# A change to a kernel

A Trainium2 kernel in Tile for eight cores. Each change is traced through the code before it is run; then its result is given, and at the end why.

## The inputs

From the reference program:

~~~python
D_MODEL = 2048
BATCH = 1
SEQ = 256
DEPTH = 2
CTX_LEN = 256
GRID_W = 64
Q_BLOCK = 128
ROPE_THETA = 10000.0
EPS = 1e-6
GQA_HEADS = 8
GQA_KV_HEADS = 2
GQA_GROUP = GQA_HEADS // GQA_KV_HEADS
GQA_HEAD_DIM = 128
GQA_WIDTH = GQA_HEADS * GQA_HEAD_DIM
MLA_HEADS = 8
MLA_NOPE_DIM = 128
MLA_ROPE_DIM = 64
MLA_QK_DIM = MLA_NOPE_DIM + MLA_ROPE_DIM
MLA_V_DIM = 128
MLA_Q_RANK = 512
MLA_KV_RANK = 512
MLA_WIDTH = MLA_HEADS * MLA_V_DIM
D_MIX = GQA_WIDTH + MLA_WIDTH
IN_SIZES = (GQA_WIDTH, GQA_KV_HEADS * GQA_HEAD_DIM, GQA_KV_HEADS * GQA_HEAD_DIM, GQA_WIDTH,
            MLA_Q_RANK, MLA_KV_RANK, MLA_ROPE_DIM, MLA_WIDTH)
D_IN = GQA_WIDTH + 2 * GQA_KV_HEADS * GQA_HEAD_DIM + GQA_WIDTH + MLA_Q_RANK + MLA_KV_RANK + MLA_ROPE_DIM + MLA_WIDTH
kernel_name = "hybrid_gqa_mla_prefix_dit"
_drawn_inputs = setup_float32
def setup_float32(seed: int = 0) -> dict:
    key = jax.random.key(0)
    ks = jax.random.split(key, 16)
    f = jnp.float32
    nrm = lambda k, shape, s: jax.random.normal(k, shape, f) * s
    return {
        "x": nrm(ks[0], (BATCH, SEQ, D_MODEL), 1.0),
        "c": nrm(ks[1], (BATCH, D_MODEL), 1.0),
        "ctx": nrm(ks[2], (BATCH, CTX_LEN, D_MODEL), 1.0),
        "c_ctx": nrm(ks[3], (D_MODEL,), 1.0),
        "w_ada": nrm(ks[4], (DEPTH, D_MODEL, 3 * D_MODEL), 0.5 * D_MODEL ** -0.5),
        "b_ada": nrm(ks[5], (DEPTH, 3 * D_MODEL), 0.01),
        "norm_g": 1.0 + nrm(ks[6], (DEPTH, D_MODEL), 0.02),
        "w_in": nrm(ks[7], (DEPTH, D_MODEL, D_IN), D_MODEL ** -0.5),
        "q_gain": 1.0 + nrm(ks[8], (DEPTH, GQA_HEAD_DIM), 0.02),
        "k_gain": 1.0 + nrm(ks[9], (DEPTH, GQA_HEAD_DIM), 0.02),
        "cq_gain": 1.0 + nrm(ks[10], (DEPTH, MLA_Q_RANK), 0.02),
        "ckv_gain": 1.0 + nrm(ks[11], (DEPTH, MLA_KV_RANK), 0.02),
        "w_uq": nrm(ks[12], (DEPTH, MLA_Q_RANK, MLA_HEADS * MLA_QK_DIM), MLA_Q_RANK ** -0.5),
        "w_ukv": nrm(ks[13], (DEPTH, MLA_KV_RANK, MLA_HEADS * (MLA_NOPE_DIM + MLA_V_DIM)), MLA_KV_RANK ** -0.5),
        "w_out": nrm(ks[14], (DEPTH, D_MIX, D_MODEL), D_MIX ** -0.5),
        "final_g": 1.0 + nrm(ks[15], (D_MODEL,), 0.02),
    }
def setup_float32(seed=0):
    import zlib
    import numpy as np
    out = dict(_drawn_inputs(seed))
    spreads = {}
    factors = {'ctx': 3.851,
     'b_ada': 8.0,
     'norm_g': 8.0,
     'q_gain': 8.0,
     'k_gain': 8.0,
     'cq_gain': 8.0,
     'ckv_gain': 8.0,
     'w_uq': 3.664,
     'final_g': 2.746}
    for name, (base, spread) in spreads.items():
        noise = np.random.default_rng([zlib.crc32(name.encode()), seed]).standard_normal(out[name].shape)
        drawn = base * np.exp(spread * noise) if base else spread * noise
        out[name] = __import__('jax').numpy.asarray(drawn.astype(out[name].dtype))
    for name, factor in factors.items():
        out[name] = (out[name] * factor).astype(out[name].dtype)
    return out
def setup_inputs():
    return {k: jnp.asarray(v).astype(jnp.bfloat16) for k, v in setup_float32(0).items()}
~~~

## The kernel

This version passes the check below. Parts that the changes do not touch are left out, as marked.

~~~python
from contextlib import ExitStack
import numpy as np
import concourse.bass as bass
from concourse import mybir
F32 = mybir.dt.float32
F32R = mybir.dt.float32r
F16 = mybir.dt.float16
BF16 = mybir.dt.bfloat16
AF = mybir.ActivationFunctionType
ALU = mybir.AluOpType
AX = mybir.AxisListType
D = 2048
EPS = 1e-6
KT = D // 128
GRID_W = 64
OFF_Q, OFF_KV, OFF_G, OFF_C, OFF_KR, OFF_M = 0, 1024, 1536, 2560, 3584, 3648
def input_shard_spec():
    return {}
def _rope_tables(rot_dim, n=256):
    rows = n // GRID_W
    row = np.repeat(np.arange(rows, dtype=np.float64), GRID_W)
    col = np.tile(np.arange(GRID_W, dtype=np.float64), rows)
    nf = rot_dim // 4
    inv = 10000.0 ** (-np.arange(nf, dtype=np.float64) / nf)
    ang = np.concatenate([row[:, None] * inv[None], col[:, None] * inv[None]], axis=-1)
    cos, sin = np.cos(ang).T, np.sin(ang).T
    return (
        np.concatenate([cos, cos], 0).astype(np.float32),
        np.concatenate([-sin, sin], 0).astype(np.float32),
    )
def _swap(n):
    m = np.zeros((n, n), np.float32)
    h = n // 2
    for i in range(n):
        m[i, (i + h) % n] = 1.0
    return m
def kernel(tc, ins, outs):
    nc = tc.nc
    out = outs[0]
    V, S, PE, G = nc.vector, nc.scalar, nc.tensor, nc.gpsimd
    pid = nc.partition_id()
    half = pid // 4
    with ExitStack() as es:
# ... lines 44 to 50 left out
        pat = es.enter_context(tc.psum_pool(name="pat", bufs=2))
        pbs = es.enter_context(tc.psum_pool(name="pbs", bufs=1))
        def mmp(shape, name="mm"):
            return pmm.tile(shape, F32, name=name, tag="mm")
        def ssp(shape, name="ss"):
            return pss.tile(shape, F32, name=name, tag="ss")
        def atp(shape, name="at"):
            return pat.tile(shape, F32, name=name, tag="at")
        ada_all = [big.tile([128, 8, 8], F32, name=f"ada_all{l}") for l in range(2)]
        c_all = big.tile([128, 8, 2, 512], F16, name="c_all")
        cs_all = big.tile([8, 512], F32R, name="cs_all")
        kv_all = big.tile([128, 8, 2, 320], F16, name="kv_all")
        y_all = [[big.tile([128, 8, 256], F16, name=f"y_all{j}{hd}") for hd in range(2)] for j in range(2)]
        h_full = big.tile([128, 2, 16, 256], F16, name="h_full")
        x_all = [h_full[:, j, :, :].rearrange("p (r b) f -> p r (b f)", b=2) for j in range(2)]
        xs_all = [big.tile([8, 256], F32R, name=f"xs_all{j}") for j in range(2)]
        f_all = [y_all[0][t][:] for t in range(2)]
        fs_all = [big.tile([128, 8, 1], F32, name=f"fs_all{t}") for t in range(2)]
# ... lines 69 to 73 left out
        def send(pairs):
            sem = next(sems)
            tot = 0
            for dst, src, pat_ in pairs:
                tot += cc.remote_dma_broadcast_einops(dst, src, remote_sem=sem, repeat=pat_)
            cc.wait_inc(sem, tot, acquire=[d for d, _, _ in pairs])
        ET = mybir.EngineType
        ms = tc.manual_schedule(engines={ET.PE, ET.Activation, ET.DVE})
        ms.__enter__()
        c_sb = const.tile([128, 2, 16], BF16, name="c_sb")
        S.dma_start(out=c_sb[:, 0, :], in_=ins["c_ctx"][:].rearrange("(p k) -> p k", k=16))
        S.dma_start(out=c_sb[:, 1, :], in_=ins["c"][0, :].rearrange("(p k) -> p k", k=16))
# ... lines 86 to 96 left out
        def compact(tab):
            t3 = tab.reshape(tab.shape[0], GRID_W and 4, GRID_W)
            h = tab.shape[0] // 2
            nf = h // 2
            r, c = np.ones((tab.shape[0], 4), np.float32), np.ones((tab.shape[0], GRID_W), np.float32)
            for o in (0, h):
                r[o:o + nf] = t3[o:o + nf, :, 0]
                c[o + nf:o + h] = t3[o + nf:o + h, 0, :]
            return np.concatenate([r, c], 1)
        def packed(parts, name, eng):
# ... lines 107 to 112 left out
            t = const.tile(list(arr.shape), F32, name=name)
# ... lines 114 to 119 left out
        row1 = const.tile([20, 128], BF16, name="row1")
        row2 = const.tile([9, 256], BF16, name="row2")
        x_t = [big.tile([128, D], BF16, name=f"x_t{t}", tag=f"x_t{t}") for t in range(4)]
        def load_x(t):
            src = ins["ctx"][0, t * 128:(t + 1) * 128, :] if t < 2 else ins["x"][0, (t - 2) * 128:(t - 1) * 128, :]
            nc.sync.dma_start(out=x_t[t][:], in_=src)
        load_x(0)
        identf, flag_, sel_, *ctabs = packed([np.eye(128), flags, selc] + [compact(t_) for t_ in (c128, s128, c64, s64)], "pack0", S)
        S.dma_start(out=row2[0:6, :], in_=ins["b_ada"][:, :].rearrange("l (s c) -> (l s) c", s=3)[:, bass.ds(pid * 256, 256)])
        S.dma_start(out=row2[6:8, :], in_=ins["norm_g"][:, bass.ds(pid * 256, 256)])
        S.dma_start(out=row2[8:9, :], in_=ins["final_g"][bass.ds(pid * 256, 256)].rearrange("(o d) -> o d", o=1))
        G.dma_start(out=row1[0:2, :], in_=ins["q_gain"][:, :])
        G.dma_start(out=row1[2:4, :], in_=ins["k_gain"][:, :])
        G.dma_start(out=row1[4:12, :], in_=ins["cq_gain"][:, :].rearrange("l (k d) -> (l k) d", d=128))
        G.dma_start(out=row1[12:20, :], in_=ins["ckv_gain"][:, :].rearrange("l (k d) -> (l k) d", d=128))
        S.preload_act_table_set("natural_log_exp_and_others")
        gates = {"src": None}
        def gate(t):
            if gates["src"] is not None:
                G.tensor_copy(t[0:1, 0, 0:1], gates["src"])
            return t
        def load_ada(l, which, ws):
            wa = ins["w_ada"][l, :, :].rearrange("(p k) (s c) -> p k s c", k=16, s=3)
            for s in which:
                if s == 2:
                    ws[s] = []
                    for hh in range(2):
                        t = gate(big.tile([128, 8, 256], BF16, name=f"wgate{l}{hh}", tag=f"x_t{2 + hh}"))
                        nc.sync.dma_start(out=t[:], in_=wa[:, hh * 8:(hh + 1) * 8, s, bass.ds(pid * 256, 256)])
                        ws[s].append(t)
                    continue
                t = gate(wpool.tile([128, 16, 256], BF16, name=f"wada{s}_{l}", tag=f"wada{s}"))
                nc.sync.dma_start(out=t[:], in_=wa[:, :, s, bass.ds(pid * 256, 256)])
                ws[s] = t
            return ws
        def load_win(l, names, d):
            wr = ins["w_in"][l, :, :].rearrange("(k p) n -> p k n", p=128)
            shapes = {
                "c": (OFF_C + pid * 128, 128),
                "kv": (OFF_KV + (pid % 4) * 128, 128),
                "kr": (OFF_KR, 64),
                "q": (OFF_Q + pid * 128, 128),
                "g": (OFF_G + pid * 128, 128),
                "m": (OFF_M + pid * 128, 128),
            }
            for nm in names:
                off, n = shapes[nm]
                t = gate(wpool.tile([128, 16, n], BF16, name=f"w{nm}{l}", tag=f"w{nm}"))
                nc.sync.dma_start(out=t[:], in_=wr[:, :, bass.ds(off, n)] if nm != "kr" else wr[:, :, off:off + n])
                d[nm] = t
            return d
        def load_mla(l):
            a = gate(wpool.tile([128, 4, 192], BF16, name=f"wuq{l}", tag="wuq"))
            nc.sync.dma_start(out=a[:], in_=ins["w_uq"][l, :, :].rearrange("(k p) n -> p k n", p=128)[:, :, bass.ds(pid * 192, 192)])
            b = gate(wpool.tile([128, 4, 256], BF16, name=f"wukv{l}", tag="wukv"))
            nc.sync.dma_start(out=b[:], in_=ins["w_ukv"][l, :, :].rearrange("(k p) n -> p k n", p=128)[:, :, bass.ds(pid * 256, 256)])
            return a, b
        def load_wout(l):
            ts = []
            for hd in range(2):
                t = gate(big.tile([128, 8, 256], BF16, name=f"wout{l}{hd}", tag=f"x_t{hd}"))
                nc.sync.dma_start(out=t[:], in_=ins["w_out"][l, hd * 1024:(hd + 1) * 1024, :].rearrange("(k p) n -> p k n", p=128)[:, :, bass.ds(pid * 256, 256)])
                ts.append(t)
            return ts
        wada0 = load_ada(0, (1,), {})
        load_ada(0, (0,), wada0)
        ident = const.tile([128, 128], BF16, name="ident")
        V.tensor_copy(ident[:], identf)
        ident16 = const.tile([128, 128], F16, name="ident16")
        V.tensor_copy(ident16[:], identf)
        onesb = const.tile([128, 128], BF16, name="onesb")
        V.memset(onesb[:], 1.0)
        onesf = const.tile([128, 128], F32, name="onesf")
        V.memset(onesf[:], 1.0)
        onesr = const.tile([128, 128], F32R, name="onesr")
        V.tensor_copy(onesr[:], onesf[:])
        onesD = const.tile([8, 128], F32R, name="onesD")
        V.tensor_scalar(onesD[:], onesf[0:8, :], 1.0 / D, None, op0=ALU.mult)
        sel = const.tile([8, 2, 128], F32R, name="selr")
        G.tensor_copy(sel[:], sel_[0:8, :].rearrange("p (s o) -> p s o", o=1).to_broadcast([8, 2, 128]))
        swap = const.tile([128, 128], F32, name="swap")
        swap64t = const.tile([64, 64], F32, name="swap64")
# ... lines 202 to 206 left out
        for i_, n_ in enumerate((128, 128, 64, 64)):
            t = const.tile([n_, 256], F32, name=f"tab{i_}")
# ... lines 209 to 214 left out
        epst = const.tile([128, 1], F32, name="epst")
# ... lines 216 to 219 left out
        sil = const.tile([128, 3, 32], F32, name="sil")
# ... lines 221 to 225 left out
        sce = const.tile([128, 16, 2, 2], F16, name="sce")
# ... lines 227 to 229 left out
        col2 = const.tile([128, 2, 9], F32, name="col2")
        def col2_mm():
            colp = atp([128, 64], "colp")
            for b in range(2):
                PE.matmul(colp[:, b * 9:(b + 1) * 9], row2[:, b * 128:(b + 1) * 128], ident[0:9, 0:9], start=True, stop=True)
            V.tensor_copy(col2[:], colp[:, 0:18].rearrange("p (b n) -> p b n", b=2))
            V.tensor_scalar(col2[:, :, 1:6:3], col2[:, :, 1:6:3], 1.0, None, op0=ALU.add)
        sce_t = {"t": sce}
        gbc = const.tile([128, 2, 256], F32, name="gbc")
        def bcast(i, col):
            gbp = atp([128, 256], "gbp")
            for b in range(2):
                dgg = wk.tile([128, 128], F32R, name="dgg", tag="f1kr", bufs=2)
                V.tensor_scalar(dgg[:], identf, col(b), None, op0=ALU.mult)
                PE.matmul(gbp[:, b * 128:(b + 1) * 128], onesr[:], dgg[:], start=True, stop=True)
            V.tensor_copy(gbc[:, i, :], gbp[:])
        def ada_part(s, ws):
            return ada_part2(ada_part1(s, ws, atp([128, 2, 4], "adap")))
        def ada_part1(s, ws, ps):
            for b in range(2):
                for k in range(16):
                    w_ = ws[s][:, k, :] if s < 2 else ws[s][k // 8][:, k % 8, :]
                    PE.matmul(ps[:, b, :], w_[:, b * 128:(b + 1) * 128], sce_t["t"][:, k, :, :].rearrange("p h j -> p (h j)"), start=(k == 0), stop=(k == 15))
            return ps
        def ada_part2(ps):
            sb = sm.tile([128, 2, 4], F32, name="adas", tag="adas")
            V.tensor_copy(sb[:], ps[:])
            return sb
        s_own = [None, None]
        def ada_sc(l, ws, pss_=None):
            msg = msg0 if l == 0 else const.tile([128, 2, 2, 2], F32, name=f"ada_msg{l}")
            for s, o in ((0, 1), (1, 0)):
                p = ada_part(s, ws) if pss_ is None else pss_[s]
                for b in range(2):
                    V.scalar_tensor_tensor(msg[:, b, o, :], p[:, b, 0:2], col2[:, b, l * 3 + s:l * 3 + s + 1], p[:, b, 2:4], op0=ALU.add, op1=ALU.add)
                    if s == 1:
                        V.tensor_scalar(msg[:, b, o, :], msg[:, b, o, :], col2[:, b, 6 + l:7 + l], None, op0=ALU.mult)
            s_own[l] = msg
            send([(ada_all[l][:], msg[:].rearrange("p b s j -> p (b s j)"), "R p f -> S p R f")])
        def ada_gate(l, ps):
            t = const.tile([128, 2, 2], F32, name=f"gate{l}")
            p = ada_part2(ps)
            for b in range(2):
                V.scalar_tensor_tensor(t[:, b, :], p[:, b, 0:2], col2[:, b, l * 3 + 2:l * 3 + 3], p[:, b, 2:4], op0=ALU.add, op1=ALU.add)
            return t
        msg0 = const.tile([128, 2, 2, 2], F32, name="ada_msg0")
        s_own[0] = msg0
        gates["src"] = None
        xo = big.tile([128, 4, 256], BF16, name="xo")
        def aview(l):
            return ada_all[l][:].rearrange("p r (b s j) -> p (r b) s j", b=2, s=2)
        def shift_cols(l, late=None):
            t = const.tile([128, 16, 2, 2], F16, name=f"shf{l}")
            if late is not None:
                S.copy(t[0:1, 0, 0, 0:1], late)
            a = aview(l)[:, :, 1, :]
            S.copy(t[:, :, 0, :], a)
            V.tensor_tensor(t[:, :, 1, :], a, t[:, :, 0, :], op=ALU.subtract)
            return t
        def rstd_into(r, ps, scale=1.0, pw=-0.5):
            S.activation(r, ps, AF.Ln, scale=scale, bias=epst[:])
            S.activation(r, r, AF.Exp, scale=pw)
        rbc = big.tile([128, 2, 256], F32, name="rbc")
        rflat = rbc[:].rearrange("p j f -> p (j f)")
        xlo = big.tile([128, 2, 16, 256], BF16, name="xlo", tag="xlo")
        h16 = xlo[:].bitcast(F16)
        def xt(t, eng):
            j, tt = t // 2, t % 2
            for k4 in range(4):
                ps = (mmp if k4 % 2 else ssp)([128, 4, 128], "xtp")
                for kk in range(4):
                    k = k4 * 4 + kk
                    PE.matmul(ps[:, kk, :], x_t[t][:, k * 128:(k + 1) * 128], ident[:], start=True, stop=True)
                dst = xlo[:, j, k4 * 4:k4 * 4 + 4, tt * 128:(tt + 1) * 128]
                (S.copy if eng[k4] == "S" else V.tensor_copy)(dst, ps[:])
        ssq = const.tile([128, 4], F32, name="ssq")
        ssqs = [ssq[:, t:t + 1] for t in range(4)]
        def rows_stat(t):
            junk = y_all[t // 2][t % 2][:].rearrange("p k f -> p (k f)")
            S.activation(junk, x_t[t][:], AF.Square, accum_out=ssqs[t])
# ... lines 310 to 313 left out
        ada_sc(0, wada0)
        gates["src"] = s_own[0][0:1, 1, 0, 1:2]
        wada1 = {}
        win0 = load_win(0, ("c", "q", "kv", "kr"), {})
        krtab = np.zeros((64, 8, 2, 64), np.float32)
        krtab[:, 0:4, 0] = 1.0
# ... lines 320 to 322 left out
        krt = const.tile([64, 2, 64], F32, name="krt")
        nc.sync.dma_start(out=krt[:], in_=nc.inline_tensor(krtab, name="krtab_d")[:, bass.ds(pid, 1), :, :].squeeze(1))
        load_win(0, ("g",), win0)
        gates["src"] = None
        load_ada(1, (1, 0), wada1)
        a0 = aview(0)
        asp = const.tile([128, 4, 16, 2], F32, name="asp")
# ... lines 330 to 333 left out
        def hk(E, k):
            for s_, dst in ((2, lambda k: h_full[:, :, k, :]), (3, hlo)):
                for j in range(2):
                    o, i, c_ = dst(k)[:, j, :], xlo[:, j, k, :], asp[:, s_, k, j:j + 1]
                    if E is S:
                        S.activation(o, i, AF.Copy, scale=c_)
                    else:
                        E.tensor_scalar(o, i, c_, None, op0=ALU.mult)
        hls = {}
        def hlo(k):
            i = k // 4
            if i not in hls:
                hls[i] = big.tile([128, 2, 4, 256], F16, name=f"hl{i}", tag=f"x_t{i}")
            return hls[i][:, :, k % 4, :]
        def h16k(E, k):
            for j in range(2):
                o, i, c_ = h16[:, j, k, :], xlo[:, j, k, :], a0[:, k, 0, j:j + 1]
                if E is S:
                    S.activation(o, i, AF.Copy, scale=c_)
                else:
                    E.tensor_scalar(o, i, c_, None, op0=ALU.mult)
        def rstd_dg(ts):
            for t in ts:
                dg = wk.tile([128, 128], F32, name="dg", tag="f1k", bufs=4)
                V.tensor_scalar(dg[:], identf, ssqs[t], None, op0=ALU.mult)
                dgs[t] = dg
        def rstd_mm(ts):
            if "rp" not in hold:
                hold["rp"] = atp([128, 512], "rxp")
            for t in ts:
                PE.matmul(hold["rp"][:, t * 128:(t + 1) * 128], onesf[:], dgs[t][:], start=True, stop=True)
        dgs = {}
        hold = {}
        flag = const.tile([128, 3], F32, name="flag")
        G.tensor_copy(flag[:], flag_.rearrange("p (r f) -> p r f", f=3)[:, bass.ds(pid, 1), :].squeeze(1))
        kg = const.tile([128, 2], F32, name="kg")
        cose = const.tile([128, 256], F32, name="cose")
        G.tensor_scalar(cose[:], cos128, 1.0, flag[:, 2:3], op0=ALU.subtract, op1=ALU.mult)
        col1 = const.tile([128, 24], F32, name="col1")
        def col1_mm():
            colq = atp([128, 24], "colq")
            PE.matmul(colq[:, 0:20], row1[:], ident[0:20, 0:20], start=True, stop=True)
            V.tensor_copy(col1[:, 0:20], colq[:, 0:20])
            PE.matmul(colq[:, 20:24], swap128, col1[:, 0:4], start=True, stop=True)
            V.tensor_copy(col1[:, 20:24], colq[:, 20:24])
            V.tensor_scalar(kg[:], col1[:, 2:4], 1.0, flag[:, 1:2], op0=ALU.subtract, op1=ALU.mult)
            V.tensor_scalar(kg[:], kg[:], 1.0, None, op0=ALU.add)
        def make_tabs(l):
            qt = const.tile([128, 2, 256], F32, name=f"qtab{l}", tag="qtab")
            kt = const.tile([128, 2, 256], F32, name=f"ktab{l}", tag="ktab")
            cg = const.tile([128, 1], F32, name=f"cgain{l}")
            V.tensor_copy(cg[:], col1[:, bass.ds(pid + half * 4 + (4 + 4 * l), 1)])
            E = G if l == 0 else V
            E.tensor_scalar(kt[:, 0, :], cose[:], 1.0, kg[:, l:l + 1], op0=ALU.add, op1=ALU.mult)
            E.tensor_scalar(kt[:, 1, :], sin128, flag[:, 2:3], col1[:, 22 + l:23 + l], op0=ALU.mult, op1=ALU.mult)
            E.tensor_scalar(qt[:, 0, :], cos128, col1[:, l:l + 1], None, op0=ALU.mult)
            E.tensor_scalar(qt[:, 1, :], sin128, col1[:, 20 + l:21 + l], None, op0=ALU.mult)
            return qt, kt, cg
        swr = const.tile([128, 128], F32R, name="swr")
        G.tensor_copy(swr[:], swap128)
        kvm = const.tile([128, 2, 320], F16, name="kvm")
        G.memset(kvm[64:128, :, 256:320], 0.0)
        def biases(bsum, win, shf, pb, names):
            ids = []
            for nm in names:
                i = ("c", "kv", "kr", "q", "g", "m").index(nm)
                ids.append(i)
                m = 64 if nm == "kr" else 128
                for k in range(KT):
                    PE.matmul(pb[:m, i, :], win[nm][:, k, :m], shf[:, k, :, :].rearrange("p h j -> p (h j)"), start=(k == 0), stop=(k == KT - 1))
            for m, lo_, hi_ in ((128, 0, 2), (64, 2, 3), (128, 3, 6)):
                g_ = [i for i in ids if lo_ <= i < hi_]
                if not g_:
                    continue
                lo_, hi_ = g_[0], g_[-1] + 1
                braw = sm.tile([128, 6, 4], F32, name="braw", tag="braw", bufs=2)
                V.tensor_copy(braw[:m, lo_:hi_, :], pb[:m, lo_:hi_, :])
                V.tensor_tensor(bsum[:m, lo_:hi_, :], braw[:m, lo_:hi_, 0:2], braw[:m, lo_:hi_, 2:4], op=ALU.add)
        win1 = {}
        bsum0 = const.tile([128, 6, 2], F32, name="bsum0")
        bsum1 = const.tile([128, 6, 2], F32, name="bsum1")
        xT = big.tile([128, 2, 512], F32, name="xT")
        xn = big.tile([128, 2, 256], F32, name="xn")
        def jv(ap):
            return ap.rearrange("p (j f) -> p j f", f=256)
# ... lines 419 to 422 left out
        class Layer:
            def __init__(L, l, win, bsum, tabs):
                L.l, L.win, L.bsum = l, win, bsum
                L.qtab, L.ktab, L.cgain = tabs
                L.lo = 0 if l == 0 else 256
                L.nq = 512 - L.lo
                L.hl = l == 0
                L.nhl = 2 if L.hl else 1
                L.tok_q = lambda h, k: h[:, l:2, k, :]
                L.cm = wk.tile([128, 2, 512], F16, name="cm", tag="cm")
                L.gs = {}
                L.PT = {}
                L.ym = [[wk.tile([128, 256], F16, name=f"ym{j}{hd}", tag=f"ym{j}{hd}") for hd in range(2)] for j in range(2)]
            def buf(L, i):
                if L.hl:
                    return h_full[:].bitcast(F32).rearrange("p j k f -> p (j k f)")[:, i * 512:(i + 1) * 512]
                if "scr" not in hold:
                    hold["scr"] = big.tile([128, 8, 512], F32, name="scr", tag="xlo")
                return hold["scr"][:, i, :]
            def gemm(L, ps, nm, tok, src, ks=range(KT), first=True, last=True):
                m = 64 if nm == "kr" else 128
                for k in ks:
                    PE.matmul(ps, L.win[nm][:, k, :m], tok(src, k), start=(first and k == 0), stop=(last and k == KT - 1))
            def gate_mm(L, nm, ks):
                if nm not in L.gs:
                    L.gs[nm] = (mmp if nm == "m" else ssp)([128, 512], "gp")
                L.gemm(jv(L.gs[nm][:, :L.nq]), nm, L.tok_q, h16 if L.hl else h_full, ks)
            def gate_pre(L, nm, b0):
                V.tensor_tensor(L.buf(b0)[:, L.lo:], L.gs[nm][:, :L.nq], rflat[:, L.lo:], op=ALU.mult)
            def gate_neg(L, nm="gm"):
                if "nb" not in L.__dict__:
                    L.nb = sm.tile([128, 2, 2], F32, name="gnb", tag="gnb", bufs=1)
                for n_ in nm:
                    i = "gm".index(n_)
                    V.tensor_scalar(L.nb[:, i, :], L.bsum[:, 4 + i, :], -1.0, None, op0=ALU.mult)
            def gate_act1(L, nm, b0, b1):
                gu, ge = L.buf(b0), L.buf(b1)
                for j in range(L.l, 2):
                    js = slice(j * 256, (j + 1) * 256)
                    S.activation(ge[:, js], gu[:, js], AF.Exp, scale=-1.0, bias=L.nb[:, "gm".index(nm), j:j + 1])
            def gate_act2(L, nm, b0, b1):
                ge = L.buf(b1)
                S.activation(ge[:, L.lo:], ge[:, L.lo:], AF.Ln, bias=onesf[:, 0:1])
                S.activation(ge[:, L.lo:], ge[:, L.lo:], AF.Exp, scale=-1.0)
            def gate_fin(L, nm, b0, b1):
                t = wk.tile([128, 512], F16, name="gs" + nm, tag="gs" + nm)
                for j in range(L.l, 2):
                    js = slice(j * 256, (j + 1) * 256)
                    V.scalar_tensor_tensor(t[:, js], L.buf(b0)[:, js], L.bsum[:, 4 + "gm".index(nm), j:j + 1], L.buf(b1)[:, js], op0=ALU.add, op1=ALU.mult)
                L.gs[nm] = t
            def c_pre(L):
                L.U = wk.tile([128, 512], F32, name="U", tag="f2k", bufs=4)
                L.csq = wk.tile([128, 512], F32R, name="csq", tag="f2k", bufs=4)
                L.bcg = sm.tile([128, 2], F32, name="bcg", tag="bcg", bufs=1)
                V.tensor_scalar(L.bcg[:], L.bsum[:, 0, :], L.cgain[:], None, op0=ALU.mult)
            def c_evacj(L, j):
                js = slice(j * 256, (j + 1) * 256)
                V.tensor_tensor(L.U[:, js], L.cp[:, js], rflat[:, js], op=ALU.mult)
                S.activation(L.cm[:, 0, js], L.U[:, js], AF.Identity, scale=L.cgain[:], bias=L.bcg[:, j:j + 1])
            def c_sq(L):
                for j in range(2):
                    js = slice(j * 256, (j + 1) * 256)
                    S.activation(L.csq[:, js], L.U[:, js], AF.Square, bias=L.bsum[:, 0, j:j + 1])
            def c_lo(L):
                for j in range(2):
                    js = slice(j * 256, (j + 1) * 256)
                    lo_ = wk.tile([128, 256], F32, name="clo", tag="f1k", bufs=4)
                    V.tensor_scalar(lo_[:], L.U[:, js], L.cgain[:], L.bcg[:, j:j + 1], op0=ALU.mult, op1=ALU.add)
                    V.tensor_tensor(L.cm[:, 1, js], lo_[:], L.cm[:, 0, js], op=ALU.subtract)
            def c_evac1(L):
                L.c_pre()
                V.tensor_tensor(L.U[:], L.cp[:], rflat, op=ALU.mult)
                for j in range(2):
                    js = slice(j * 256, (j + 1) * 256)
                    S.activation(L.cm[:, 0, js], L.U[:, js], AF.Identity, scale=L.cgain[:], bias=L.bcg[:, j:j + 1])
                L.c_sq()
                L.c_lo()
            def c_send(L):
                csp = atp([128, 512], "csp") if L.hl else pbs.tile([128, 512], F32, name="csp", tag="pb")
                PE.matmul(csp[0:1, :], onesr[:, 0:1], L.csq[:], start=True, stop=True)
                csr = wk.tile([1, 512], F32R, name="csr", tag="f2k", bufs=4)
                S.copy(csr[:], csp[0:1, :])
                send([
                    (c_all[:, :, 0:L.nhl, :], L.cm[:, 0:L.nhl, :], "R p h f -> S p R h f"),
                    (cs_all[:], csr[:], "R p f -> S (R p) f"),
                ])
            def kv_evac1(L):
                ku = L.ku = wk.tile([128, 256], F32 if L.hl else F32R, name="ku", tag="f1k" if L.hl else "f1kr", bufs=4 if L.hl else 2)
                V.tensor_tensor(ku[:], L.kvp[:], rbc[:, bass.ds(half, 1), :].squeeze(1), op=ALU.mult)
                V.tensor_scalar(ku[:], ku[:], L.bsum[:, 1, bass.ds(half, 1)], None, op0=ALU.add)
                L.ksq = wk.tile([128, 256], F32R, name="ksq", tag="f1kr", bufs=2)
                S.activation(L.ksq[:], ku[:], AF.Square)
                kru = L.kru = wk.tile([128, 64], F32, name="kru", tag="kru")
                V.tensor_tensor(kru[:64, :], L.krp[:64, :], rflat[:64, bass.ds(pid * 64, 64)], op=ALU.mult)
                V.tensor_scalar(kru[:64, :], kru[:64, :], L.bsum[:64, 2, bass.ds(half, 1)], None, op0=ALU.add)
            def kv_mid(L):
                L.kst = atp([128, 256], "kst")
                PE.matmul(L.kst[:], onesr[:], L.ksq[:], start=True, stop=True)
                L.krot = atp([128, 320], "krot")
                PE.matmul(L.krot[:, 0:256], swap128 if L.hl else swr[:], L.ku[:], start=True, stop=True)
                PE.matmul(L.krot[:64, 256:320], swap64, L.kru[:64, :], start=True, stop=True)
            def kv_evac2(L):
                ku, kru = L.ku, L.kru
                krs = wk.tile([128, 256], F32, name="krs", tag="f1k", bufs=4)
                rstd_into(krs[:], L.kst[:], scale=1.0 / 128, pw=flag[:, 0:1])
                V.tensor_tensor(ku[:], ku[:], L.ktab[:, 0, :], op=ALU.mult)
                kt2 = wk.tile([128, 256], F32, name="kt2", tag="f1k", bufs=4)
                V.tensor_tensor(kt2[:], L.krot[:, 0:256], L.ktab[:, 1, :], op=ALU.mult)
                V.tensor_tensor(ku[:], ku[:], kt2[:], op=ALU.add)
                krt2 = wk.tile([128, 64], F32, name="krt2", tag="krt2")
                V.tensor_tensor(kru[:64, :], kru[:64, :], krt[:, 0, :], op=ALU.mult)
                V.tensor_tensor(krt2[:64, :], L.krot[:64, 256:320], krt[:, 1, :], op=ALU.mult)
                if L.hl:
                    V.tensor_tensor(ku[:], ku[:], krs[:], op=ALU.mult)
                    S.copy(kvm[:, 0, 0:256], ku[:])
                    V.tensor_tensor(kru[:64, :], kru[:64, :], krt2[:64, :], op=ALU.add)
                    S.copy(kvm[:64, 0, 256:320], kru[:64, :])
                    V.tensor_tensor(kvm[:, 1, 0:256], ku[:], kvm[:, 0, 0:256], op=ALU.subtract)
                    V.tensor_tensor(kvm[:64, 1, 256:320], kru[:64, :], kvm[:64, 0, 256:320], op=ALU.subtract)
                else:
                    V.tensor_tensor(kvm[:64, 0, 256:320], kru[:64, :], krt2[:64, :], op=ALU.add)
                    V.tensor_tensor(kvm[:, 0, 0:256], ku[:], krs[:], op=ALU.mult)
                send([(kv_all[:, :, 0:L.nhl, :], kvm[:, 0:L.nhl, :], "R p h f -> S p R h f")])
            def q_evac1(L):
                lo = L.lo
                L.qu = L.buf(0)
                qu = L.qu
                V.tensor_tensor(qu[:, lo:], L.qp[:, :L.nq], rflat[:, lo:], op=ALU.mult)
                for j in range(L.l, 2):
                    V.tensor_scalar(qu[:, j * 256:(j + 1) * 256], qu[:, j * 256:(j + 1) * 256], L.bsum[:, 3, j:j + 1], None, op0=ALU.add)
                L.qsq = wk.tile([128, 512], F32R, name="qsq", tag="f2k", bufs=4)
                S.activation(L.qsq[:, lo:], qu[:, lo:], AF.Square)
                L.qT = wk.tile([128, 2, 512], F16, name="qT", tag="qT")
                if L.hl:
                    S.activation(L.qT[:, 0, 0:256], qu[:, 0:256], AF.Copy, scale=col1[:, 0:1])
                    V.scalar_tensor_tensor(L.qT[:, 1, 0:256], qu[:, 0:256], col1[:, 0:1], L.qT[:, 0, 0:256], op0=ALU.mult, op1=ALU.subtract)
            def q_mid(L):
                L.stp = atp([128, 4, 2], "stp")
                for t in range(L.lo // 128, 4):
                    PE.matmul(L.stp[:, t, :], L.qsq[:, t * 128:(t + 1) * 128], onesr[:, 0:2], start=True, stop=True)
                L.qrot = atp([128, 256], "rot")
                PE.matmul(L.qrot[:], swap128, L.qu[:, 256:512], start=True, stop=True)
            def q_evac2(L):
                t0 = L.lo // 128
                L.sq = sm.tile([128, 4, 1], F32, name="sq", tag="sq", bufs=1)
                S.activation(L.sq[:, t0:, :], L.stp[:, t0:, 0:1], AF.Ln, scale=1.0 / 128, bias=epst[:])
                S.activation(L.sq[:, t0:, :], L.sq[:, t0:, :], AF.Exp, scale=-0.5)
                L.rope(L.qT[:, :, 256:512], L.qu[:, 256:512], L.qrot[:], 128, L.qtab[:, 0, :], L.qtab[:, 1, :])
                V.tensor_scalar(L.sq[:, t0:, :], L.sq[:, t0:, :], 128 ** -0.5, None, op0=ALU.mult)
            def rope(L, dst, src, rp, n, cosT, sinT):
                t2 = wk.tile([128, 256], F32, name="rt2", tag="f1k", bufs=4)
                V.tensor_tensor(src, src, cosT, op=ALU.mult)
                V.tensor_tensor(t2[:n, :], rp, sinT, op=ALU.mult)
                if L.hl:
                    V.tensor_tensor(t2[:n, :], src, t2[:n, :], op=ALU.add)
                    S.copy(dst[:, 0, :], t2[:n, :])
                    V.tensor_tensor(dst[:, 1, :], t2[:n, :], dst[:, 0, :], op=ALU.subtract)
                else:
                    V.tensor_tensor(dst[:, 0, :], src, t2[:n, :], op=ALU.add)
            def stats(L):
                rkp = atp([128, 512], "rkp")
                PE.matmul(rkp[:], sel[:, 1, :], cs_all[:], start=True, stop=True)
                L.rckv = L.buf(1)
                rstd_into(L.rckv, rkp[:])
            def stats2(L):
                stc = atp([128, 4, 2], "stc")
                for t in range(4):
                    PE.matmul(stc[:, t, :], cs_all[:, t * 128:(t + 1) * 128], sel[:, :, 0], start=True, stop=True)
                L.scq = sm.tile([128, 4, 2], F32, name="scq", tag="scq", bufs=1)
                rstd_into(L.scq[:], stc[:])
                L.sqm = sm.tile([128, 4, 1], F32, name="sqm", tag="sqm", bufs=1)
                V.tensor_scalar(L.sqm[:], L.scq[:, :, 0:1], 192 ** -0.5, None, op0=ALU.mult)
            def v_copy(L):
                L.vraw = wk.tile([128, 2, 256], F16, name="vraw", tag="vraw")
                V.tensor_copy(L.vraw[:], kvv[:, bass.ds(half + 2, 1), :, 0, 0:256].squeeze(1))
            def v_mm(L):
                vflat = L.vraw[:].rearrange("p a f -> p (a f)")
                vp = atp([128, 4, 128], "vp")
                for t in range(4):
                    PE.matmul(vp[:, t, :], vflat[:, t * 128:(t + 1) * 128], ident16[:], start=True, stop=True)
                L.vg = wk.tile([128, 4, 128], F16, name="vg", tag="vg")
                S.copy(L.vg[:], vp[:])
            def up(L, ps, w, c0, n0, part=(0, 1)):
                its = [(h, kk) for h in range(L.nhl) for kk in range(4)]
                n = len(its)
                for i in range(n * part[0] // 2, n * (part[1] + 1) // 2):
                    h, kk = its[i]
                    PE.matmul(ps, w(kk), c_all[:, c0 + kk, h, n0:512], start=(i == 0), stop=(i == n - 1))
            def kn_mm(L):
                L.knp = mmp([128, 512], "knp")
                L.up(L.knp[:], lambda kk: L.wukv[:, kk, 0:128], 4, 0)
            def kn_evac(L):
                L.kn = wk.tile([128, 2, 512], F16, name="kn", tag="kn")
                if L.hl:
                    L.knf = L.buf(2)
                    V.tensor_tensor(L.knf, L.knp[:], L.rckv, op=ALU.mult)
                    S.copy(L.kn[:, 0, :], L.knf)
                else:
                    V.tensor_tensor(L.kn[:, 0, :], L.knp[:], L.rckv, op=ALU.mult)
            def kn_lo(L):
                G.tensor_tensor(L.kn[:, 1, :], L.knf, L.kn[:, 0, :], op=ALU.subtract)
            def qr_mm(L):
                L.qrp = pbs.tile([128, 512], F32, name="qrp", tag="pb")
                L.up(L.qrp[:64, :L.nq], lambda kk: L.wuq[:, kk, 128:192], 0, L.lo)
            def qr_evac(L):
                L.qr0 = L.buf(3)
                L.qr = wk.tile([64, 2, 512], F16, name="qr", tag="qr")
                S.copy(L.qr0[:64, L.lo:], L.qrp[:64, :L.nq])
            def qn_mm(L, part):
                if part[0] == 0:
                    L.qnp = mmp([128, 512], "qnp")
                L.up(L.qnp[:, :L.nq], lambda kk: L.wuq[:, kk, 0:128], 0, L.lo, part)
            def qn_evac(L):
                L.qn = wk.tile([128, 2, 512], F16, name="qn", tag="cm")
                S.copy(L.qn[:, 0, L.lo:], L.qnp[:, :L.nq])
                if L.hl:
                    V.tensor_tensor(L.qn[:, 1, L.lo:], L.qnp[:, :L.nq], L.qn[:, 0, L.lo:], op=ALU.subtract)
            def qr_mid(L):
                L.rrot = mmp([128, 256], "rot")
                PE.matmul(L.rrot[:64, :], swap64, L.qr0[:64, 256:512], start=True, stop=True)
            def qr_rope(L):
                if L.hl:
                    S.copy(L.qr[:, 0, 0:256], L.qr0[:64, 0:256])
                    V.tensor_tensor(L.qr[:, 1, 0:256], L.qr0[:64, 0:256], L.qr[:, 0, 0:256], op=ALU.subtract)
                L.rope(L.qr[:, :, 256:512], L.qr0[:64, 256:512], L.rrot[:64, :], 64, cos64, sin64)
            def vm_mm(L):
                L.vmp = pbs.tile([128, 4, 128], F32, name="vmp", tag="pb")
                for t in range(4):
                    for kk in range(4):
                        PE.matmul(L.vmp[:, t, :], c_all[:, 4 + kk, 0, t * 128:(t + 1) * 128], L.wukv[:, kk, 128:256], start=(kk == 0), stop=(kk == 3))
            def vm_evac(L):
                L.vm = wk.tile([128, 4, 128], F16, name="vm", tag="vm")
                V.tensor_tensor(L.vm[:], L.vmp[:], L.scq[:, :, 1:2].to_broadcast([128, 4, 128]), op=ALU.mult)
        class Unit:
            def __init__(u, L, hd, j, tt):
                u.L, u.hd, u.j, u.t, u.tt = L, hd, j, j * 2 + tt, tt
                u.nkv = 256 if j == 0 else 512
                u.nb = u.nkv // 128
            def score(u):
                L = u.L
# ... lines 663 to 673 left out
            def soft(u):
                L = u.L
                sp = u.sp[:].rearrange("p a f -> p (a f)")[:, :u.nkv]
                sc = L.sq[:, u.t, :] if u.hd == 0 else L.sqm[:, u.t, :]
                nm = sm.tile([128, 1], F32, name="nm", tag="nm")
                V.tensor_reduce(nm[:], sp, axis=AX.X, op=ALU.max, negate=True)
                nbias = sm.tile([128, 1], F32, name="nbias", tag="nbias")
                V.tensor_tensor(nbias[:], nm[:], sc, op=ALU.mult)
                u.P = wk.tile([128, 512], F16, name="P", tag="P", bufs=3)
                u.sume = sm.tile([128, 1], F32, name="sume", tag="sume")
                S.activation(u.P[:, :u.nkv], sp, AF.Exp, scale=sc, bias=nbias[:], accum_out=u.sume[:])
            def norm(u):
                ri = sm.tile([128, 1], F32, name="ri", tag="ri")
                V.reciprocal(ri[:], u.sume[:])
                u.dgp = wk.tile([128, 128], F16, name="dgp", tag="dgp", bufs=2)
                V.tensor_scalar(u.dgp[:], ident16[:], ri[:], None, op0=ALU.mult)
            def trans(u):
                u.ptp = atp([128, 4, 128], "ptp")
                for b in range(u.nb):
                    PE.matmul(u.ptp[:, b, :], u.P[:, b * 128:(b + 1) * 128], u.dgp[:], start=True, stop=True)
            def pcopy(u, E=None):
                key = (u.hd, u.j)
                if u.tt == 0:
                    u.L.PT[key] = wk.tile([128, 4, 256], F16, name="PT", tag="PT", bufs=2)
                dst = u.L.PT[key][:, :u.nb, u.tt * 128:(u.tt + 1) * 128]
                (V.tensor_copy if (u.tt == 0 or E is V) else S.copy)(dst, u.ptp[:, :u.nb, :])
            def pcopy2(u):
                dst = u.L.PT[(u.hd, u.j)]
                h_ = u.nb // 2
                ts_ = slice(u.tt * 128, (u.tt + 1) * 128)
                V.tensor_copy(dst[:, :h_, ts_], u.ptp[:, :h_, :])
                S.copy(dst[:, h_:u.nb, ts_], u.ptp[:, h_:u.nb, :])
            def av(u):
                L = u.L
                PT, vv = L.PT[(u.hd, u.j)], L.vg if u.hd == 0 else L.vm
                u.opx = atp([128, 512], "op")
                u.op = u.opx[:, 0:256]
                for b in range(u.nb):
                    PE.matmul(u.op, vv[:, b, :], PT[:, b, :], start=(b == 0), stop=(b == u.nb - 1))
            def out(u):
                y = u.L.ym[u.j][u.hd]
                V.tensor_tensor(y[:], u.op, u.L.gs["gm"[u.hd]][:, u.j * 256:(u.j + 1) * 256], op=ALU.mult)
                send([(y_all[u.j][u.hd][:], y[:], "R p f -> S p R f")])
        def xop(bs):
            for b in bs:
                ps = ssp([128, 512], "xop")
                for t in range(4):
                    PE.matmul(ps[:, t * 128:(t + 1) * 128], xo[:, t, b * 128:(b + 1) * 128], ident[:], start=True, stop=True)
                S.copy(xT[:, b, :], ps[:])
        ops = {}
        def outp(hd, j, b):
            if hd == 0:
                ops[j, b] = (mmp if j == 0 else ssp)([128, 256], "wop")
            ps = ops[j, b]
            for r in range(8):
                PE.matmul(ps[:], hold["wout0"][hd][:, r, b * 128:(b + 1) * 128], y_all[j][hd][:, r, :], start=(hd == 0 and r == 0), stop=(hd == 1 and r == 7))
        def loads_mla0():
            gates["src"] = L.cm[0:1, 1, 511:512]
            L.wuq, L.wukv = load_mla(0)
            gates["src"] = None
        def loads0():
            gates["src"] = kvm[0:1, 1, 256:257]
            load_win(0, ("m",), win0)
            gates["src"] = None
            nc.sync.dma_start(out=xo[:, 0:2, :], in_=ins["ctx"][0, :, :].rearrange("(t p) d -> p t d", p=128)[:, :, bass.ds(pid * 256, 256)])
            nc.sync.dma_start(out=xo[:, 2:4, :], in_=ins["x"][0, :, :].rearrange("(t p) d -> p t d", p=128)[:, :, bass.ds(pid * 256, 256)])
            load_ada(0, (2,), wada0)
            hold["wout0"] = load_wout(0)
            load_win(1, ("c", "kv", "kr", "q"), win1)
        def loads_a(src):
            gates["src"] = src
            hold["mla1"] = load_mla(1)
            load_win(1, ("g",), win1)
            gates["src"] = None
        def loads2():
            gates["src"] = kvm[0:1, 0, 0:1]
            load_ada(1, (2,), wada1)
            hold["wout1"] = load_wout(1)
            gates["src"] = None
        col1_mm()
        tabs0 = make_tabs(0)
        xt(1, "VVVS")
        rows_stat(1)
        shf0 = const.tile([128, 16, 2, 2], F16, name="shf0")
        S.copy(shf0[:, :, 0, :], a0[:, :, 1, :])
        xt(2, "VSVS")
        xt(3, "VSVS")
# ... lines 761 to 767 left out
        def gk(ps, nm, tok, ks):
            m = 64 if nm == "kr" else 128
            for k in ks:
                for src in (h_full[:, :, k, :], hlo(k)):
                    n_ = cnt.get(nm, 0)
                    cnt[nm] = n_ + 1
                    PE.matmul(ps, win0[nm][:, k, :m], tok(src), start=(n_ == 0), stop=(n_ == 31))
        def gc(*ks):
            gk(jv(cp[:]), "c", lambda h: h, ks)
        def gq(*ks):
            gk(jv(qp[:]), "q", lambda h: h, ks)
        cnt = {}
        pb = pbs.tile([128, 6, 4], F32, name="pb", tag="pb")
# ... lines 781 to 806 left out
        gq(1)
        biases(bsum0, win0, shf0, pb, ("c",))
        gc(8)
        gq(2)
# ... lines 811 to 813 left out
        L = Layer(0, win0, bsum0, tabs0)
        L.cp, L.qp = cp, qp
        L.kvp = mmp([128, 256], "kvp")
        L.krp = ssp([128, 64], "krp")
# ... lines 818 to 823 left out
        for k in range(10, 16):
            h16k(G, k)
        biases(bsum0, win0, shf0, pb, ("kv", "kr"))
        gk(L.kvp[:], "kv", lambda h: h[:, bass.ds(half, 1), :].squeeze(1), range(16))
        gk(L.krp[:64, :], "kr", lambda h: h[:, bass.ds(half, 1), bass.ds((pid % 4) * 64, 64)].squeeze(1), range(16))
        L.c_send()
        L.kv_evac1()
# ... lines 831 to 836 left out
        L.stats2()
        biases(bsum0, win0, shf0, pb, ("q", "g"))
        L.q_evac1()
        L.gate_mm("g", range(10))
# ... lines 841 to 845 left out
        U = [Unit(L, hd, j, tt) for hd in range(2) for j in range(2) for tt in range(2)]
# ... lines 847 to 860 left out
        U[1].pcopy()
        biases(bsum0, win0, shf0, pb, ("m",))
        L.kn_evac()
        U[3].score()
# ... lines 865 to 887 left out
        U[3].out()
        loads_a(L.ym[1][0][0:1, 0:1])
        L.gate_mm("m", range(8, 16))
        L.gate_pre("m", 6)
# ... lines 892 to 912 left out
        U[6].pcopy()
        U[5].out()
        outp(0, 0, 0)
        U[7].norm()
        U[7].trans()
        outp(0, 0, 1)
        U[7].pcopy2()
        U[7].av()
        U[7].out()
        gates["src"] = L.ym[1][1][0:1, 0:1]
        load_win(1, ("m",), win1)
        gates["src"] = None
        xop((0,))
        outp(0, 1, 0)
        apb = pbs.tile([128, 6, 4], F32, name="apb", tag="pb")
        ada_part1(1, wada1, apb[:, 0:2, :])
        outp(0, 1, 1)
        xop((1,))
        ada_part1(0, wada1, apb[:, 2:4, :])
        adas1 = const.tile([128, 6, 4], F32, name="adas1")
        V.tensor_copy(adas1[:, 0:4, :], apb[:, 0:4, :])
        ada_sc(1, wada1, [adas1[:, 2:4, :], adas1[:, 0:2, :]])
        xm = [wk.tile([128, 2, 256], F16, name="xm", tag=("vraw", "vg")[j]) for j in range(2)]
        xq = {}
        def xo1(j, b, done=False):
            xs_ = xT[:, b, j * 256:(j + 1) * 256]
            if not done:
                outp(1, j, b)
            V.scalar_tensor_tensor(xs_, ops[j, b][:], hold["gate0"][:, b, j:j + 1], xs_, op0=ALU.mult, op1=ALU.add)
            xq[j, b] = wk.tile([128, 256], BF16, name="xq", tag="xq", bufs=3)
            S.activation(xq[j, b][:], xs_, AF.Square)
            V.tensor_scalar(xm[j][:, b, :], xs_, s_own[1][:, b, 0, j:j + 1], None, op0=ALU.mult)
        def xsend(j):
            xsp = atp([128, 256], "xsp")
            for b in range(2):
                PE.matmul(xsp[0:1, :], onesb[:, 0:1], xq[j, b][:], start=(b == 0), stop=(b == 1))
            xr = wk.tile([1, 256], F32R, name="xr", tag="f1kr", bufs=2)
            V.tensor_copy(xr[:], xsp[0:1, :])
            send([
                (x_all[j], xm[j][:].rearrange("p b f -> p (b f)"), "R p f -> S p R f"),
                (xs_all[j][:], xr[:], "R p f -> S (R p) f"),
            ])
        outp(1, 0, 0)
        hold["gate0"] = ada_gate(0, ada_part1(2, wada0, atp([128, 2, 4], "adap")))
        xo1(0, 0, True)
        xo1(0, 1)
        xo1(1, 0)
        xsend(0)
        xo1(1, 1)
        shf1 = shift_cols(1)
        pb = pbs.tile([128, 6, 4], F32, name="pb", tag="pb")
        biases(bsum1, win1, shf1, pb, ("c",))
        xsend(1)
        biases(bsum1, win1, shf1, pb, ("kv", "kr", "q", "g", "m"))
        def xnt():
            for tt in range(2):
                ps = mmp([128, 2, 128], "xnp")
                for b in range(2):
                    PE.transpose(ps[:, b, :], xT[:, b, 256 + tt * 128:256 + (tt + 1) * 128], identf)
                V.tensor_copy(xn[:, tt, :], ps[:].rearrange("p b f -> p (b f)"))
        L = Layer(1, win1, bsum1, make_tabs(1))
        L.wuq, L.wukv = hold["mla1"]
        def rx(j):
            rp = atp([128, 256], "rxp")
            PE.matmul(rp[:], onesD[:], xs_all[j][:], start=True, stop=True)
            rstd_into(rbc[:, j, :], rp[:])
        L.cp = mmp([128, 512], "cp")
        L.kvp = mmp([128, 256], "kvp")
        L.krp = ssp([128, 64], "krp")
        L.c_pre()
        rx(0)
        L.gemm(L.cp[:, 0:256], "c", lambda h, k: h[:, 0, k, :], h_full)
        rx(1)
        L.c_evacj(0)
        L.gemm(L.cp[:, 256:512], "c", lambda h, k: h[:, 1, k, :], h_full)
        L.c_evacj(1)
        L.gemm(L.kvp[:], "kv", tok_kv, h_full)
        L.gemm(L.krp[:64, :], "kr", tok_kr, h_full)
        L.kv_evac1()
        L.c_sq()
        L.qp = ssp([128, 512], "qp")
        L.gemm(jv(L.qp[:, :256]), "q", L.tok_q, h_full, ks=range(0, 8))
        L.kv_mid()
        L.c_send()
        L.gemm(jv(L.qp[:, :256]), "q", L.tok_q, h_full, ks=range(8, 16))
        L.kv_evac2()
        loads2()
        L.q_evac1()
        L.stats()
        L.stats2()
        L.kn_mm()
        L.q_mid()
        L.qr_mm()
        L.qn_mm((0, 1))
        L.kn_evac()
        L.q_evac2()
        L.qr_evac()
        A = [Unit(L, 0, 1, tt) for tt in range(2)]
        M = [Unit(L, 1, 1, tt) for tt in range(2)]
# ... lines 1012 to 1059 left out
        def fout(hd, tt):
            if hd == 0:
                fps[tt] = ssp([128, 256], "fop")
            ps = fps[tt]
            for r in range(8):
                PE.matmul(ps[:], y_all[1][hd][:, r, tt * 128:(tt + 1) * 128], wout1[hd][:, r, :], start=(hd == 0 and r == 0), stop=(hd == 1 and r == 7))
            if hd == 0:
                return
            tmp = wk.tile([128, 256], F32, name="ftmp", tag="f1k", bufs=4)
            V.tensor_tensor(tmp[:], ps[:], gbc[:, 0, :], op=ALU.mult)
            V.tensor_tensor(xn[:, tt, :], tmp[:], xn[:, tt, :], op=ALU.add)
        fout(0, 0)
        fout(0, 1)
        for tt in range(2):
            fout(1, tt)
            tmp = xn[:, tt, :]
            fst = sm.tile([128, 1], F32, name="fst", tag="fst")
            fj = wk.tile([128, 256], BF16, name="fj", tag="xq", bufs=3)
            S.activation(fj[:], tmp, AF.Square, accum_out=fst[:])
            fm = wk.tile([128, 256], F16, name="fm", tag=("vraw", "vg")[tt])
# ... lines 1080 to 1084 left out
        for tt in range(2):
            fs = sm.tile([128, 1], F32, name="fsum", tag="fsum")
            V.tensor_reduce(fs[:], fs_all[tt][:].rearrange("p r o -> p (r o)"), axis=AX.X, op=ALU.add)
            rstd_into(fs[:], fs[:], scale=1.0 / D)
            ot = big.tile([128, D], BF16, name="ot", tag=f"x_t{tt}")
# ... lines 1090 to 1095 left out
~~~

## The check

Each version is built for the chip and then run in the instruction-level simulator with its race detector on. The run must end, and the outputs must be finite and agree with the reference within bounds. A version can fail by a data race, a semaphore race, a deadlock, NaN or inf, wrong values, a read of memory that it has not written, or a refusal by the build. The simulator fills memory that was never written with NaN and refuses most reads of bytes that still belong to an earlier tile. Tile gives a tile its slot at its first write; tiles of one tag take their slots in the order in which the code first writes them, while other ready work may be reordered; a deadlock over slots is found when the kernel is built.

## Change 1, to the kernel above

~~~diff
--- before.py
+++ after.py
@@ -136,7 +136,7 @@
         gates = {"src": None}
         def gate(t):
             if gates["src"] is not None:
-                G.tensor_copy(t[0:1, 0, 0:1], gates["src"])
+                (S.copy if gates.get("act") else G.tensor_copy)(t[0:1, 0, 0:1], gates["src"])
             return t
         def load_ada(l, which, ws):
             wa = ins["w_ada"][l, :, :].rearrange("(p k) (s c) -> p k s c", k=16, s=3)
@@ -919,9 +919,9 @@
         U[7].pcopy2()
         U[7].av()
         U[7].out()
-        gates["src"] = L.ym[1][1][0:1, 0:1]
+        gates["src"], gates["act"] = L.ym[1][1][0:1, 0:1], True
         load_win(1, ("m",), win1)
-        gates["src"] = None
+        gates["src"] = gates["act"] = None
         xop((0,))
         outp(0, 1, 0)
         apb = pbs.tile([128, 6, 4], F32, name="apb", tag="pb")
@@ -956,14 +956,14 @@
         hold["gate0"] = ada_gate(0, ada_part1(2, wada0, atp([128, 2, 4], "adap")))
         xo1(0, 0, True)
         xo1(0, 1)
+        shf1 = shift_cols(1)
         xo1(1, 0)
         xsend(0)
         xo1(1, 1)
-        shf1 = shift_cols(1)
         pb = pbs.tile([128, 6, 4], F32, name="pb", tag="pb")
         biases(bsum1, win1, shf1, pb, ("c",))
         xsend(1)
-        biases(bsum1, win1, shf1, pb, ("kv", "kr", "q", "g", "m"))
+        biases(bsum1, win1, shf1, pb, ("kv", "kr"))
         def xnt():
             for tt in range(2):
                 ps = mmp([128, 2, 128], "xnp")
@@ -985,6 +985,7 @@
         rx(1)
         L.c_evacj(0)
         L.gemm(L.cp[:, 256:512], "c", lambda h, k: h[:, 1, k, :], h_full)
+        biases(bsum1, win1, shf1, pb, ("q",))
         L.c_evacj(1)
         L.gemm(L.kvp[:], "kv", tok_kv, h_full)
         L.gemm(L.krp[:64, :], "kr", tok_kr, h_full)
@@ -998,6 +999,7 @@
         L.kv_evac2()
         loads2()
         L.q_evac1()
+        biases(bsum1, win1, shf1, pb, ("g", "m"))
         L.stats()
         L.stats2()
         L.kn_mm()
~~~

### Trace

1. The hunks, in order.
   - `gate` picks `S.copy` or `G.tensor_copy` by `gates["act"]`. It writes one element of a tile's partition 0.
   - The `wm` load of layer 1 is gated on ACT, source `L.ym[1][1][0:1, 0:1]`. Tag `wm` is touched.
   - `shf1 = shift_cols(1)` moves ahead of `xo1(1, 0)`. It reads `ada_all[1]` and writes const tile `shf1`.
   - The second `biases` of layer 1 shrinks to `("kv", "kr")`. It touches `pb`, columns 1 and 2.
   - `biases(..., ("q",))` goes after the second `c` gemm. It touches `pb` column 3 and `bsum1[:, 3]`.
   - `biases(..., ("g", "m"))` goes after `L.q_evac1()`. It touches `pb` columns 4 and 5, `bsum1[:, 4:6]`, tag `braw`.

2. Is the ACT gate legal and fed? The source is F16 in SBUF, the destination BF16 in SBUF, both on partition 0. The source is written by `u.out`, `V.tensor_tensor(y[:], ...)`, in `U[7].out()` just before. `gates.get("act")` is falsy on earlier calls, because the dict starts with only `src`. The new `wm` tile must wait for the layer 0 `wm` readers, among them `biases(..., ("m",))` and `L.gate_mm("m", range(8, 16))`, all earlier on PE. ACT waits only on earlier work; the next ACT item is the `xop` copy. This closes on `U[7].out()`.

3. Does the moved `shift_cols(1)` read bytes before arrival? `ada_sc(1, ...)` ends in `send([(ada_all[l][:], ...)])`, whose `cc.wait_inc(sem, tot, acquire=...)` acquires the destination, and it stands before `outp(1, 0, 0)`. ACT may now sit on the peers' messages ahead of `xo1(1, 0)`. A peer's message needs `adas1`, which comes from `apb` earlier in program order, ahead of any wait on `shf1`. No cycle across cores appears. Closed by that order.

4. Is each bias written before its reader? `c_pre` reads `bsum[:, 0, :]`, written by the `("c",)` call. `kv_evac1` reads columns 1 and 2, from the `("kv", "kr")` call. `q_evac1` reads `L.bsum[:, 3, j:j + 1]`, from the new `("q",)` call: ids is `[3]`, the slice 3:4. For `("g", "m")` ids is `[4, 5]`, the slice 4:6. Their readers, the layer 1 gate steps, are in lines left out (1012 to 1059) or not called earlier in what is printed; nothing is concluded there.

5. Do the split groups harm sums in the bank? Each name runs k = 0..15 with `start` at 0 and `stop` at 15, and one group ends before another starts. The Trainium skill's PSUM page says the flag clears bits, not data, so finished columns survive. Copies out of `pb` and later matmuls into it are ordered by Tile's bank tracking. Closed by `start=(k == 0)` in each completed group.

6. How long does `pb` live now? `pbs` is `psum_pool(name="pbs", bufs=1)`, and layer 1's `pb` has `tag="pb"`, one slot. Other users of that tag: layer 0's `pb`, `apb`, `qrp`, `vmp`, and in `c_send`, `csp = atp(...) if L.hl else pbs.tile([128, 512], F32, name="csp", tag="pb")`. For layer 1, `L.hl = l == 0` is False, so `csp` takes the tag. Before the change, all of `pb` was finished before `Layer(1, ...)`.

7. The order after it: `("c",)`, `("kv", "kr")`, `("q",)` write `pb`; then `kv_mid`; then `c_send` with `PE.matmul(csp[0:1, :], ...)`, first write of `csp`; then the q gemm, `kv_evac2`, `q_evac1`; then `("g", "m")` with 32 matmuls into `pb[:, 4, :]` and `pb[:, 5, :]` and a DVE copy. The `("q",)` call is ahead of `csp` and harmless.

8. Can `csp` get the slot? A tile's release depends on all its accessors, so `pb` is held until the last `V.tensor_copy(braw[:m, lo_:hi_, :], pb[:m, lo_:hi_, :])` of `("g", "m")`. That copy needs 32 PE matmuls placed after the `csp` matmul. Could these move up? `manual_schedule(engines={ET.PE, ET.Activation, ET.DVE})` keeps PE in written order. The `csp` matmul waits for the slot, and the matmuls that would free it stand behind it on PE. `bufs=1` gives no second slot.

9. Would it appear instead as a read of stale bytes? The slot is not handed over before the release, so no access to another tile's bytes is reached. The cycle over the slot comes first, on every schedule, and is found while building. The gate, the shift and the early q bias hold up. The forecast is a deadlock on tag `pb`, between `csp` and the late `("g", "m")` biases.

Verdict before the run: it deadlocks (chance of passing: 3 in 100).

### Result

The version deadlocked.

~~~text
concourse.bass_interp.DeadlockException: Deadlock detected!
Tile csp_1723 (needed by I-1724, InstMatmult from kernel.py::502) is waiting for a slot of tag 'pb' of pool 'pbs' (bufs=1); all of that tag's slots are held by pb_1518.
If the tiles on a line above must be live at the same time, raise bufs= for their tag or give some of them another tag.
Core 0, ins I-1726, InstTensorCopy from kernel.py::504 deadlocked waiting for instruction I-1724, InstMatmult from kernel.py::502 to complete in instruction I-1726
Core 0, ins I-1728, InstRemoteDMABroadcastHostgenTriggerAnt from kernel.py::78 deadlocked waiting for instruction I-1726, InstTensorCopy from kernel.py::504 to complete in instruction I-1728
Core 0, ins I-1729, InstRemoteWaitInc from kernel.py::79 deadlocked waiting for instruction I-1728, InstRemoteDMABroadcastHostgenTriggerAnt from kernel.py::78 to complete in instruction I-1729
Core 0, ins I-1730, InstMatmult from kernel.py::445 deadlocked waiting for instruction I-1724, InstMatmult from kernel.py::502 to start in instruction I-1730
Core 0, ins I-1731, InstMatmult from kernel.py::445 deadlocked waiting for instruction I-1730, InstMatmult from kernel.py::445 to start in instruction I-1731
Core 0, ins I-1732, InstMatmult from kernel.py::445 deadlocked waiting for instruction I-1731, InstMatmult from kernel.py::445 to start in instruction I-1732
Core 0, ins I-1736, InstMatmult from kernel.py::445 de
~~~

## Trying a fix

Step 8 found this: csp_1723, needed by I-1724 at line 502, waits for the only slot of 'pb', held by pb_1518, whose late ("g", "m") group stands behind it on PE. That group needs its own tile, first written after csp, which keeps its new place.

~~~diff
--- before.py
+++ after.py
@@ -1000,5 +1000,6 @@
         loads2()
         L.q_evac1()
-        biases(bsum1, win1, shf1, pb, ("g", "m"))
+        pbg = pbs.tile([128, 6, 4], F32, name="pbg", tag="pb")
+        biases(bsum1, win1, shf1, pbg, ("g", "m"))
         L.stats()
         L.stats2()
~~~

The last use of pb is now the copy of the ("q",) call, ahead of csp on every engine. The slot then passes pb, csp, pbg, qrp, each finished before the next first write. pbg is read only in columns 4 and 5, which its matmuls write, so no NaN arises. PSUM grows by nothing. The remaining risk is an early reader of bsum1 or a slot fault in the left-out lines, which looks small. Chance of passing: 90 in 100.

The patched version passed the check.

The run confirms that a separate `pbg` removes the slot cycle and that the left-out lines hide no second fault for this check; the patched version was not run on a chip. The patch cures the fault and gives up no part of the change. `pbg` still waits for `csp`, and `qrp` for `pbg`. In "csp, which keeps its new place" the new place can only be that of the late group: the change moved the `("g", "m")` call, not `L.c_send()`.

## Why change 1 failed

A slot is held until all accessors of its tile are done. This rule comes from Tile's release of a tile, and the deadlock message bears it out. A wait for the slot therefore must not stand, in an engine's kept order, ahead of work that the holder's release needs. Before the change, all of `pb` was finished before `Layer(1, ...)`, so nothing of it was left on PE behind `L.c_send()`.

On a chip. The build stops while the instructions are being ordered, so no program exists and nothing reaches a chip.

The trace in hindsight. The forecast was right, and steps 6 to 8 decided it. Step 3 holds: `cc.wait_inc` only declares the count and holds no engine, so the wait for the peers' messages falls on the later accesses of `ada_all[1]`, first the `S.copy` in `shift_cols(1)`, and none of the peers' messages into `ada_all[1]` depends on that wait. Step 4 left the readers of columns 4 and 5 open because lines are left out. The ACT gate, the moved `shift_cols(1)` and the early q bias remain in the patched version, which passed with all of them together; no run tested any of them alone.

To carry over. When late uses of a pool tile are moved past other code, list every first write of the same tag in between, including tags chosen by a condition, and count the slots against the kept order of each engine involved.
